# A change to a kernel

A Trainium2 kernel in raw Bass. Each change is traced through the code before it is run; then its result is given, and at the end why.

## The inputs

From the reference program:

~~~python
D_MODEL = 1024
BATCH = 1
SEQ = 512
DEPTH = 1
HEAD_DIM = 64
N_HEADS_NSA = 8
N_KV_NSA = 2
GROUP_NSA = N_HEADS_NSA // N_KV_NSA
N_HEADS_FOX = 8
MIX_WIDTH = (N_HEADS_NSA + N_HEADS_FOX) * HEAD_DIM
NSA_Q_W = N_HEADS_NSA * HEAD_DIM
NSA_KV_W = N_KV_NSA * HEAD_DIM
FOX_W = N_HEADS_FOX * HEAD_DIM
PROJ_SIZES = (NSA_Q_W, NSA_KV_W, NSA_KV_W, NSA_KV_W, NSA_KV_W, NSA_KV_W, NSA_KV_W,
              3 * N_HEADS_NSA, FOX_W, FOX_W, FOX_W, N_HEADS_FOX)
IN_WIDTH = sum(PROJ_SIZES)
D_FF = 2816
D_PLE = 256
ROPE_THETA = 500000.0
ROT_DIM = HEAD_DIM // 4
CMP_BLOCK = 32
CMP_STRIDE = 16
CMP_HIDDEN = 256
SEL_BLOCK = 64
SEL_TOPK = 16
WINDOW = 512
NSA_Q_BLOCK = 32
FOX_Q_BLOCK = 128
FORCED_SCORE = 1e6
EPS = 1e-6
NEG = -1e30
N_META = 16
HGRN_HEADS = 8
HGRN_EXPAND = 128
HGRN_FDIM = HGRN_HEADS * HGRN_EXPAND
HGRN_VDIM = D_MODEL
HGRN_HEAD_V = HGRN_VDIM // HGRN_HEADS
CONV_DIM = D_MODEL
CONV_WIDTH = 3
FFN_CONV_WIDTH = 3
CHUNK = 64
IN_TOTAL = sum(IN_SIZES)
def setup_inputs(seed=0):
    out = dict(first_inputs(seed))
    for name, value in second_inputs(seed + 1).items():
        if name != "x":
            out[name + "_2"] = value
    return out
def setup_inputs(seed=0):
    import zlib
    import numpy as np
    out = dict(_drawn_inputs(seed))
    spreads = {}
    factors = {'q_norm_nsa': 2.757,
     'k_norm_cmp': 3.819,
     'k_norm_slc': 5.796,
     'k_norm_win': 6.628,
     'cmp_pos_k': 8.0,
     'cmp_pos_v': 3.469,
     'ffn2_norm': 3.491,
     'ple_gate_norm': 6.872,
     'ple_norm': 2.844,
     'lb_param_2': 8.0,
     'attn_norm_w_2': 4.246,
     'hgrn_norm_w_2': 61.747,
     'ffn_norm_w_2': 26.692,
     'ffn_conv_b_2': 40.075,
     'final_norm_w_2': 7.79}
    for name, (base, spread) in spreads.items():
        noise = np.random.default_rng([zlib.crc32(name.encode()), seed]).standard_normal(out[name].shape)
        drawn = base * np.exp(spread * noise) if base else spread * noise
        out[name] = jnp.asarray(drawn.astype(out[name].dtype))
    for name, factor in factors.items():
        out[name] = (out[name] * factor).astype(out[name].dtype)
    return out
~~~

## The kernel

This version passes the check below. Parts that the changes do not touch are left out, as marked.

~~~python
from contextlib import ExitStack
import concourse.bass as bass
from concourse import mybir
F32 = mybir.dt.float32
F32R = mybir.dt.float32r
BF16 = mybir.dt.bfloat16
U8 = mybir.dt.uint8
ACT = mybir.ActivationFunctionType
ALU = mybir.AluOpType
AX_X = mybir.AxisListType.X
P = 128
D = 1024
KD = D // P
S = 512
M = 16
T = M + S
TT = S // P
F = 2816
FT = F // P
# ... lines 20 to 26 left out
HB = T // 2
HS = S // 2
# ... lines 29 to 35 left out
LEVELS = 9
# ... lines 37 to 42 left out
PATTERN = "DD" + "SSSSSSSSD" * 2
# ... lines 44 to 49 left out
W_PLP = W_UP2 + 22
# ... lines 51 to 54 left out
W_DN3 = W_UP3 + 22
# ... lines 56 to 70 left out
    for t, rows in enumerate(ROWS):
        at = 0
# ... lines 73 to 82 left out
def used_count(u):
    return 1 + 2 * (u + 1) + 6 * sum(u >= w for w in (W_IN1 - 1 - PHANTOM, W_PLP, W_PLG - 1 - PHANTOM, W_DN3 + 10))
# ... lines 85 to 96 left out
        self.conv = "C" in pattern
        self.kinds = ["open"] * 2 + [KINDS[c] for c in pattern] + ["embed"] * embed + ["down"] * (FT // 2)
        self.end = first + len(self.kinds)
        self.sevens = [first + o for o, k in enumerate(self.kinds) if k == "seven"]
        self.downs = [first + o for o, k in enumerate(self.kinds) if k == "down"]
        self.at, pos = {}, PIECES // 2 * (first % 2)
# ... lines 103 to 118 left out
FFNS = (Ffn(0, W_UP1, PATTERN), Ffn(1, W_UP2, PATTERN, 1, PATTERN.count("S")),
# ... lines 120 to 224 left out
def build(nc, a, out):
    ctx = ExitStack()
    with ctx:
# ... lines 228 to 234 left out
        def at(name, shape, off, dt=F32):
            return nc.alloc_sbuf_tensor_at(name, shape, dt, offset=base + off)
# ... lines 237 to 242 left out
        XN = area(2 * KD * T * 4)
# ... lines 244 to 250 left out
        TMP = area(4 * T * 4)
        tmp = at("tmp", [P, 4, T], TMP)
        ident = sb("ident", [P, P])
# ... lines 254 to 265 left out
        ones1 = sb("ones1", [P, 1])
        epsc = sb("epsc", [P, 1])
# ... lines 268 to 272 left out
        std = sb("std", [P, 112])
        rstd = sb("rstd", [P, 112])
# ... lines 275 to 279 left out
        AR = area(2 * FT * S * 4)
# ... lines 281 to 288 left out
        acth2 = at("acth2", [P, 4, 2, S], AR + 45056, F32R)
        actl2 = at("actl2", [P, 4, 2, S], AR + 61440, F32R)
# ... lines 291 to 314 left out
        otok = at("otok", [P, TT, D], XN + 4096)
# ... lines 316 to 322 left out
        osq = at("osq", [P, S], XN)
# ... lines 324 to 333 left out
        eT = at("eT", [P, KD, T], XN + KD * T * 4)
# ... lines 335 to 342 left out
        V = at("V", [P, TT + 1, D], AR + 50688)
# ... lines 344 to 348 left out
        Am = at("Am", [M, VH, M], AM)
        fold = at("fold", [P, 64], AM)
        Amx = at("Amx", [P, 2, S], COS)
        vmeta = [at("vmeta0", [M, UC], HEADONES), at("vmeta1", [M, UC], LEFT)]
        x_meta = at("x_meta", [P, KD, 48], LEFT + 1024, F32R)
        Tev = at("Tev", [P, 4224], AR + 16896)
# ... lines 355 to 361 stand in the diff
        def sem(name):
            return ctx.enter_context(nc.semaphore(name))
        const_in = sem("const_in")
        ident_in = sem("ident_in")
        masks_in = sem("masks_in")
        gains_in = sem("gains_in")
# ... lines 368 to 390 left out
        tiles_done = sem("tiles_done")
# ... lines 392 to 401 left out
        h_ready = sem("h_ready")
        sq_ready = sem("sq_ready")
        sq_added = sem("sq_added")
        ssq_done = sem("ssq_done")
        std_ready = sem("std_ready")
        rstd_ready = sem("rstd_ready")
# ... lines 408 to 417 left out
        actl_done = sem("actl_done")
# ... lines 419 to 509 left out
        fT = sem("fT")
        hg_ready = sem("hg_ready")
        f_ready = [sem("f_ready0"), sem("f_ready1")]
        block = ctx.enter_context(nc.Block())
        def col(name, c=0, n=1):
            t, r = column(name, c)
            return cols[:, t, r:r + n]
        def w_view(buf, slot, kt):
            return buf[:, slot, :].rearrange("p (k n) -> p k n", k=kt)
        whi_f = whi[:].rearrange("p s n -> p (s n)")
        wlo_f = wlo[:].rearrange("p s n -> p (s n)")
        def piece(buf, f, u, j, n=1):
            s0 = f.slot(u, j) * PIECE
            return buf[:, s0:s0 + n * PIECE]
        def block_of(buf, f, u, j):
            return piece(buf, f, u, j).rearrange("p (k n) -> p k n", k=4)
# ... lines 526 to 528 left out
        def freed(f, u, j):
# ... lines 530 to 532 left out
            if f.kind(v) == "down" and i < 2:
                return tiles_done, used_count(v - 1) + (4 if f.side(v) == 10 else 1)
            return tiles_done, used_count(v)
        def rounded_piece(f, u, j):
            last = {"seven": HI_ORDER[-1], "direct": 3, "conv": 3, "down": 2}[f.kind(u)]
            return (hi_ready, u + 1) if j >= last else (piece_hi, PIECE_HI[u, j])
        def split_piece(f, u, j):
            if (u, j) in PIECE_REST:
                return piece_rest, PIECE_REST[u, j]
            last = LO_ORDER[-1] if f.kind(u) == "seven" else 3
            return (lo_ready, u + 1) if j == last else (piece_lo, PIECE_LO[u, j])
# ... lines 544 to 547 left out
        def pairs(buf, lo_, hi_, w, g=None):
            x = buf if g is None else buf[:, HG * g:HG * (g + 1)]
# ... lines 550 to 557 left out
        def k_update(lv, g):
            end = M + S // 2 if lv == LEVELS - 2 else T
            k2 = pairs(K, M, end, 1 << lv, g)[:, :, :, 0, :]
            n = end - M >> lv + 1
            return k2, block_decays(lv, g)[:, :, 0:n, 1].unsqueeze(3).to_broadcast([P, HG, n, 1 << lv])
        SSQ, RB, EB = 7, 6, 5
        def rb_view(whole):
# ... lines 565 to 570 stand in the diff
                src = src.flatten_outer_dims()
            if len(src.shape) == 2:
                src = src.rearrange("a b -> (a b)")
            return src.rearrange("(a b) -> a b", b=P)
        @block.sync
        def _(sp):
            def const(dst, src):
                sp.dma_start(dst, src).then_inc(const_in, 16)
            sp.dma_start(ident[:], a["k_ident"]).then_inc(ident_in, 16)
# ... lines 580 to 597 left out
            for name in HEAD_ROWS:
                for half in range(2):
                    sp.dma_start(rows_t[r:r + 1, 2, half * HD:(half + 1) * HD], a[name]).then_inc(rows_in, 16)
# ... lines 601 to 618 left out
            def ffn(f, wa, wb, wd, beside=None):
                gate, up_ = col_unit(wa), col_unit(wb) if isinstance(wb, str) else wb
                rows = a[wd][0].rearrange("(u k p) n -> p u k n", p=P, k=2)
# ... lines 622 to 640 left out
            def cmp_weights(n, half):
                w1_in = a[("cmp_k_w1", "cmp_v_w1")[n]][0].rearrange("(k p) n -> p k n", p=P)
                sp.dma_start(w1[:, n, 8 * half:8 * half + 8], w1_in[:, 8 * half:8 * half + 8]).then_inc(cmp_in[n], 16)
            for u in range(4):
                load(W_IN1 + u, (s + u) % 2, KD, w(u * UC))
            sp.wait_ge(h_ready, 2 * KD)
# ... lines 647 to 680 left out
            for i in range(TT):
                sp.wait_ge(f_ready[0], i + 1)
                sp.wait_ge(f_ready[1], i + 1)
                sp.dma_start(out[0, i * P:(i + 1) * P, :], y_tok[:, i, :]).then_inc(stored, 16)
            sp.wait_ge(stored, 16 * TT)
        @block.gpsimd
        def _(pool):
# ... lines 688 to 709 left out
            def down_lo(f, u):
                rows = raw[:, u % 2, :].rearrange("p (e n) -> p e n", e=2)
# ... lines 712 to 812 left out
        def _(act):
# ... lines 814 to 821 left out
            def square_of(m, n, src, c0, total=3):
                if n > total:
                    act.wait_ge(sq_added, (KD - 1) * m + n - total)
                nc.scalar.activation(tmp[:, n % total if n else total, c0:T], src, ACT.Square).then_inc(sq_ready, 1)
            def root(m, first, at_=0):
                act.wait_ge(ssq_done, m + 1)
                nc.scalar.activation(std[:, at_ + first:at_ + 5], ps[:, SSQ, at_ + first:at_ + 5], ACT.Sqrt, bias=epsc[:, 0:1],
                                     scale=1.0 / D).then_inc(std_ready, 1)
            def rounded(w, n, dst, gain, c0):
                act.wait_ge(h_ready, KD * w + n + 1)
                nc.scalar.activation(dst[:, n, c0:T], h[:, n, c0:T], ACT.Copy, scale=col(gain, n)).then_inc(xh_ready, 1)
# ... lines 833 to 835 left out
            def seven_hi(f, u, j):
# ... lines 837 to 843 left out
                nc.scalar.activation(block_of(whi_f, f, u, j), src, ACT.Copy).then_inc(hi_ready if j == HI_ORDER[-1] else piece_hi, 1)
            def direct_hi(f, u, j):
                act.wait_ge(raw_in[u % 2], raw_count(u))
                act.wait_ge(*freed(f, u, j))
                nc.scalar.activation(piece(whi_f, f, u, j), raw[:, u % 2, j * PIECE:(j + 1) * PIECE], ACT.Copy).then_inc(piece_hi if j < 3 else hi_ready, 1)
            def down_hi(f, u, c):
                rows = raw[:, u % 2, :].rearrange("p (e n) -> p e n", e=2)
# ... lines 851 to 854 left out
                done.then_inc(hi_ready if c else piece_hi, 1 + PHANTOM if c and u == f.end - 1 and not f.conv else 1)
            def embed_hi(f, u):
                act.wait_ge(raw_in[u % 2], raw_count(u))
                act.wait_ge(*freed(f, u, 3))
                nc.scalar.activation(piece(whi_f, f, u, 0, 4), raw[:, u % 2, :], ACT.Copy).then_inc(hi_ready, 1)
            def xf_of(n, gain):
                nc.scalar.activation(xf[:, n, :], h[:, n, M:T], ACT.Copy, scale=col(gain, n)).then_inc(xf_ready, 1)
# ... lines 862 to 865 left out
            def silu_pair(f, i):
# ... lines 867 to 869 left out
                else:
                    act.wait_ge(gate_scaled, FT * f.g + 2 * i + 2)
                    src = tmp[:, 0:2, M:T]
                nc.scalar.activation(tmp[:, 0:2, M:T], src, ACT.Silu).then_inc(gate_done, 2)
            def acth_pair(f, d):
                act.wait_ge(up_scaled, FT * f.g + 2 * d + 2)
                if d < 3:
                    act.wait_ge(piece_done, PIECE_DONE[f.sevens[-1], (1, 2, 4)[d]])
                else:
                    act.wait_ge(tiles_done, used_count(f.downs[d - 4] if d >= 4 else f.sevens[-1]))
                nc.scalar.activation(acth2[:, d % 4], act_f[:, 2 * d:2 * d + 2, :], ACT.Copy).then_inc(acth_done, 2)
# ... lines 881 to 889 left out
            def up_period(f, i):
# ... lines 891 to 909 left out
                elif after in ("direct", "conv"):
# ... lines 911 to 916 left out
            def ffn(f, gain, first=None, between=None):
# ... lines 918 to 925 left out
                for i in range(2, UPS):
# ... lines 927 to 931 left out
                    if f.conv and i == UPS - 2:
                        acth_pair(f, 0)
                        acth_pair(f, 1)
                if not f.conv:
                    acth_pair(f, 0)
                    acth_pair(f, 1)
                for c in range(2):
                    down_hi(f, f.downs[0], c)
                if between is not None:
                    between()
                for d in range(11):
                    if d + 2 < 11:
                        acth_pair(f, d + 2)
# ... lines 945 to 950 stand in the diff
                nc.scalar.activation(p_f[:], ps[:, b:b + 2, :], ACT.Copy).then_inc(ph_ready, 1)
                act.wait_ge(ph_ready, 1)
                nc.scalar.activation(p_h[:], p_f[:], ACT.Copy).then_inc(ph_ready, 1)
            def square(first, tile):
                for u in range(4):
# ... lines 956 to 964 left out
            def piece_of(slot, c):
                d = slice(c * LO_PIECE, (c + 1) * LO_PIECE)
                return nc.scalar.activation(whi[:, slot, d], raw[:, slot, d], ACT.Copy)
            for n in range(KD):
                act.wait_ge(h_ready, n + 1)
                nc.scalar.activation(xh[:, n, M:T], ps[:, X_BANK[n], :], ACT.Copy, scale=col("ffn1_norm", n)).then_inc(xh_ready, 1)
# ... lines 971 to 983 left out
            for n in range(KD):
                square_of(0, n, h[:, n, M:T], M)
# ... lines 986 to 989 left out
            root(0, 1)
# ... lines 991 to 1007 left out
            def head_square_of(n):
# ... lines 1009 to 1012 left out
                nc.scalar.activation(tmp[:, 0, 0:S], uT[:, t, :], ACT.Square).then_inc(usq, 1)
            def head_std(n):
# ... lines 1015 to 1017 left out
                nc.scalar.activation(tmp[:, 1, 0:S], ps[:, SUM_BANK, :], ACT.Sqrt, bias=epsc[:, 0:1], scale=1.0 / HD).then_inc(ustd, 1)
# ... lines 1019 to 1039 left out
            def fox_values(b):
                act.wait_ge(tiles_done, tile0(W_IN1) + 12 + 8 + b + 1)
                for i in range(2 * (b % 2), 2 * (b % 2) + 2):
                    nc.scalar.activation(vtok[:, i, 2 * P + b // 2 * UC:2 * P + (b // 2 + 1) * UC], ps[:, b, i % 2 * UC:(i % 2 + 1) * UC],
                                         ACT.Copy, scale=rstd[:, 1 + i:2 + i]).then_inc(vf_ready, 1)
# ... lines 1045 to 1186 left out
            def diagonals(b):
                for half in range(2):
                    nc.scalar.activation(diag[:, half, BLOCKS[b], :], ident[:], ACT.Copy,
                                         scale=rstd[:, 2 * b + half:2 * b + half + 1]).then_inc(diag_made, 1)
# ... lines 1191 to 1243 left out
            def gate_q(i, hi_next):
# ... lines 1245 to 1256 left out
                nc.scalar.activation(K[:, heads, :], Fg[:, heads, :], ACT.Copy, scale=-1.0, bias=1.0).then_inc(k_made, 1)
# ... lines 1258 to 1297 left out
            for p in range(1, HALVES + 1):
                if p % 2 == 0:
# ... lines 1300 to 1305 left out
                    nc.scalar.activation(tmp[:, j, C0:T], src, ACT.Sigmoid).then_inc(sig_done, 1)
# ... lines 1307 to 1317 left out
            for n in range(2, 4):
                with act.Fori(0, 4) as i:
                    if n == 3:
                        for j in range(2, 4):
                            act.wait_ge(p2_lin, 16 * n + 4 * i + j + 1)
                            nc.scalar.activation(tmp[:, j:j + 1, C0:T], tmp[:, j:j + 1, C0:T], ACT.Sigmoid).then_inc(sig_done, 1)
# ... lines 1324 to 1329 left out
            def meta_rest(u):
                act.wait_ge(tiles_done, used_count(W_IN2 + 32 + u))
# ... lines 1332 to 1334 left out
            def meta_values(u):
                act.wait_ge(vm_added, u + 1)
                for n in range(2 * u, 2 * u + 2):
                    r = 32 * (n % 4)
                    nc.scalar.activation(Vm[r:r + M, n // 4, :], V[0:M, 0, n * P:(n + 1) * P], ACT.Copy, scale=rstd[0:M, 0:1]).then_inc(vm_spread, 1)
# ... lines 1340 to 1345 left out
            def head_squares(n):
                act.wait_ge(o2_mm, n + 1)
                for i in range(TT):
                    nc.scalar.activation(hsqs[:, n, M + i * P:M + (i + 1) * P], ps[:, HEAD_BANK[n % 4], i * P:(i + 1) * P], ACT.Square,
                                         accum_out=std[:, 40 + 4 * n + i:41 + 4 * n + i]).then_inc(hsq, 1)
                act.wait_ge(hsq, TT * (n + 1))
                nc.scalar.activation(std[:, 4 * n:4 * n + 4], std[:, 40 + 4 * n:44 + 4 * n], ACT.Sqrt, bias=epsc[:, 0:1],
                                     scale=1.0 / P).then_inc(hstd, 1)
# ... lines 1354 to 1356 left out
            for n in range(VH + 4):
                if n in range(1, VH + 1):
                    head_squares(n - 1)
                if n == 1:
                    act.wait_ge(meta_mm, 1)
                    nc.scalar.activation(rbs[:, 0:P], ps[:, 5, 0:P], ACT.Square).then_inc(meta_sq, 1)
                if n == 2:
                    act.wait_ge(meta_mm, 2)
                    nc.scalar.activation(rbs[:, P:2 * P], ps[:, 5, P:2 * P], ACT.Sqrt, bias=epsc[:, 0:1], scale=1.0 / P).then_inc(meta_sq, 1)
                if n >= 4:
                    out_rounded(n - 4)
            act.wait_ge(xl_ready, 7 * KD)
            square(W_OUT2, lambda n: pass_on(6, 5, n, xh, "ffn_norm_w_2", 0))
            root(6, 0)
# ... lines 1371 to 1388 stand in the diff
                dve.wait_ge(xh_ready, KD * v + n + 1)
                nc.vector.scalar_tensor_tensor(lo_part[:, n, c0:T], h[:, n, c0:T], col(gain, n), hi_part[:, n, c0:T].bitcast(F32),
                                               ALU.mult, ALU.subtract).then_inc(xl_ready, 1)
            def add_square(m, n, c0, total=3):
                dve.wait_ge(sq_ready, KD * m + n + 1)
                if n > 1:
                    dve.wait_ge(sq_added, (KD - 1) * m + n - 1)
                nc.vector.tensor_tensor(tmp[:, total, c0:T], tmp[:, total, c0:T], tmp[:, n % total, c0:T], ALU.add).then_inc(sq_added, 1)
            def rsqrt(m, first, at_=0):
                dve.wait_ge(std_ready, m + 1)
                nc.vector.reciprocal(rstd[:, at_ + first:at_ + 5], std[:, at_ + first:at_ + 5]).then_inc(rstd_ready, 1)
# ... lines 1400 to 1408 left out
            def seven_sum(f, u, j):
                out_ = block_of(wsum_f, f, u, j)
                dve.wait_ge(*freed(f, u, j))
                if j == 1:
                    dve.wait_ge(raw_in[u % 2], raw_count(u))
                    x, y, op = raw_block(u, 0, 1), raw_block(u, 1, 1), ALU.add
# ... lines 1415 to 1423 left out
            def seven_rest(f, u, j):
                if (u, j) in PIECE_REST:
                    dve.wait_ge(*rounded_piece(f, u, j))
                    src = raw_block(u, *RAW_OF[j]) if j in RAW_OF else block_of(wsum_f, f, u, j)
                    nc.vector.tensor_tensor(block_of(wlo_f, f, u, j), src, block_of(whi_f, f, u, j).bitcast(F32), ALU.subtract).then_inc(piece_rest, 1)
# ... lines 1429 to 1443 left out
            def seven_begun(f, u):
# ... lines 1445 to 1447 left out
                nc.vector.tensor_tensor(q[:, 1, :], q[:, 1, :], q[:, 2, :], ALU.add).then_inc(seven_step, 1)
                dve.wait_ge(piece_done, PIECE_DONE[u, 3])
                if f.conv:
                    dve.wait_ge(gate_done, FT * f.g + 2 * ((u - f.first) // 2) + 2)
                rows_free(f, u)
                nc.vector.tensor_tensor(out_rows(f, u)[:, 0, 0:HS], ps[:, b + 1, 0:HS], q[:, 0, :], ALU.add).then_inc(seven_step, 1)
            def rows_free(f, u):
                if u - f.first >= 2:
                    dve.wait_ge(prod_done, FT * f.g + 2 * ((u - f.first) // 2))
            def out_rows(f, u):
                return tmp[:, 2:4, 0:S] if (u - f.first) % 2 else tmp[:, 0:2, M:T]
            def seven_taken(f, u):
# ... lines 1460 to 1463 left out
                dve.wait_ge(tiles_done, used_count(u))
                s0 = dst[:, 0, HS:HS + 1]
                cross = bass.AP(tensor=s0.tensor, offset=s0.offset, ap=[s0.ap[0], [T - HS, 2], [1, HS]])
                nc.vector.tensor_tensor(cross, ps[:, b + 2:b + 4, 0:HS], q[:, 3, :].unsqueeze(1).to_broadcast([P, 2, HS]), ALU.add).then_inc(seven_step, 1)
                dve.wait_ge(seven_step, 4 * v + 1)
                nc.vector.tensor_tensor(dst[:, 1, HS:S], ps[:, b, 0:HS], q[:, 1, :], ALU.add).then_inc(seven_step, 1)
# ... lines 1470 to 1472 left out
            def gate_taken(f, u):
# ... lines 1474 to 1477 left out
                for j in range(2):
                    dve.wait_ge(tiles_done, used_count(u - 1) + j + 1)
                    nc.vector.tensor_tensor(dst[:, j], ps[:, b + j, :], rbs[:, M:T], ALU.mult).then_inc(gate_scaled, 1)
            def conv_taken(f, u):
# ... lines 1482 to 1484 left out
                for j in range(2):
                    dve.wait_ge(tiles_done, used_count(u - 1) + j + 1)
                    nc.vector.tensor_tensor(tmp[:, j, C0:T].rearrange("p (a b) -> p a b", a=2), ps[:, 2 * j:2 * j + 2, 0:258],
                                            rbs[:, C0:T].rearrange("p (a b) -> p a b", a=2), ALU.mult).then_inc(conv_in, 1)
                for j in range(2):
# ... lines 1490 to 1493 left out
                    nc.vector.tensor_scalar(y, at_[:, M:T], tap[2], cols[:, t, r + 2 * p + j:r + 2 * p + j + 1], ALU.mult, ALU.add).then_inc(conv_step, 1)
                    for k in (1, 0):
                        dve.wait_ge(conv_step, s0 + 2 - k)
                        nc.vector.scalar_tensor_tensor(y, at_[:, M - 2 + k:T - 2 + k], tap[k], y, ALU.mult, ALU.add).then_inc(conv_step, 1)
# ... lines 1498 to 1569 left out
            def ffn_down(u_last, scale, rest=None):
                for n in range(KD):
                    dve.wait_ge(tiles_done, used_count(u_last - 1) + n + 1)
                    nc.vector.scalar_tensor_tensor(h[:, n, M:T], ps[:, n, :], scale, h[:, n, M:T],
                                                   ALU.mult, ALU.add).then_inc(h_ready, 1)
                    if rest is not None and n:
                        rest(n - 1)
                if rest is not None:
                    rest(KD - 1)
# ... lines 1579 to 1738 left out
            def last_norm(s):
                t = NORMED[13]
                if s in LAST_NORM[:TT]:
                    j = LAST_NORM.index(s)
                    piece = tmp[:, 1, j * P:(j + 1) * P]
# ... lines 1744 to 2001 left out
            for n in range(2, 4):
                with dve.Fori(0, 4) as i:
# ... lines 2004 to 2011 left out
                    if n == 2:
                        for j in range(2):
                            scaled(t2[j], j, rb4)
                        for j in range(2):
# ... lines 2016 to 2025 left out
                            nc.vector.scalar_tensor_tensor(y1, tmp[:, j:j + 1, C0:T - 1], wc(1), y1, ALU.mult, ALU.add).then_inc(p2_step, 1)
                            dve.wait_ge(p2_step, s0 + 2)
                            y2 = YB[:, bass.ds(2 * i + j, 1), C0 + 2:T]
                            nc.vector.scalar_tensor_tensor(y2, tmp[:, j:j + 1, C0:T - 2], wc(0), y2, ALU.mult, ALU.add).then_inc(p2_free, 2)
                    if n == 3:
                        for j in range(2):
                            scaled(t2[j], j)
                        for j in range(2):
                            scaled(t2[2 + j], 2 + j)
                            dve.wait_ge(p2_lin, l0_ + 2 + j)
                            nc.vector.tensor_tensor(tile(YB, j), tile(YB, j), tmp[:, j:j + 1, C0:T], ALU.mult).then_inc(p2_free, 1)
                        for j in range(2):
                            dve.wait_ge(sig_done, 32 + 2 * i + j + 1)
                            dve.wait_ge(p2_free, f0 + j + 1)
                            nc.vector.tensor_tensor(tile(YB, j), tile(YB, j), tmp[:, 2 + j:3 + j, C0:T], ALU.mult).then_inc(p2_free, 1)
            for buf in (GA, YB):
                nc.vector.memset(buf[:, :, 0:C0], 0.0).then_inc(q_zero, 1)
            dve.wait_ge(q_zero, 5)
            dve.wait_ge(meta_sel, len(META_LEVELS))
            nc.vector.tensor_scalar(Am[:], Am[:], rstd[0:M, 0:1], None, ALU.mult).then_inc(am_scaled, 1)
            dve.wait_ge(a_spread, 2)
            for u in range(4):
                dve.wait_ge(tiles_done, used_count(W_IN2 + 32 + u))
                dve.wait_ge(vm_copied, u + 1)
                f = slice(u * UC, (u + 1) * UC)
                nc.vector.tensor_tensor(V[0:M, 0, f], ps[0:M, 3 * (u % 2), 0:UC], vmeta[u % 2][:], ALU.add).then_inc(vm_added, 1)
                nc.vector.tensor_tensor(V[:, 1:5, f],
                                        ps[:, 3 * (u % 2):3 * (u % 2) + 3, :].rearrange("p b c -> p (b c)")[:, UC:5 * UC].rearrange("p (i c) -> p i c", i=4),
                                        rstd[:, 1:5].unsqueeze(2).to_broadcast([P, 4, UC]), ALU.mult).then_inc(vev, 1)
            def head_scaled(n):
                r = rstd[:, 64 + 4 * n:68 + 4 * n]
                dve.wait_ge(hstd, n + 1)
                nc.vector.reciprocal(r, std[:, 4 * n:4 * n + 4]).then_inc(hrstd, 1)
# ... lines 2059 to 2061 left out
            def head_gated(n):
                gain = col("hgrn_norm_w_2")
# ... lines 2064 to 2066 left out
                nc.vector.tensor_tensor(GA[:, n, :], GA[:, n, :], YB[:, n, :], ALU.add).then_inc(normed, 1)
# ... lines 2068 to 2070 left out
            def meta_gated():
                gain = col("hgrn_norm_w_2")
                heads = lambda x: x.rearrange("p (n m) -> p n m", n=VH)
                dve.wait_ge(meta_sq, 2)
                nc.vector.reciprocal(rbs[:, 2 * P:3 * P], rbs[:, P:2 * P]).then_inc(meta_step, 1)
# ... lines 2076 to 2088 left out
            for n in range(KD):
                dve.wait_ge(tiles_done, tile0(W_OUT2) + n + 1)
                nc.vector.tensor_tensor(halves(h[:, n, C0:T]), halves(h[:, n, C0:T]), bank2(OUT2_PAIR[n], C0), ALU.add).then_inc(h_ready, 1)
                rest_of(7, n, xh, xl, "ffn_norm_w_2", 0)
                if n:
                    add_square(6, n, 0)
# ... lines 2095 to 2106 stand in the diff
            def products(j, e, slot, xs, splits, banks, k):
                wh, wl = w_view(whi, slot, KD), w_view(wlo, slot, KD)
                for q, (w, x) in enumerate(((wh, xs[0]), (wl, xs[0]), (wh, xs[1]))):
                    for c0, n, b in splits:
                        last = mm(ps[:, j * banks + b, 0:n], w[:, k, e * P:(e + 1) * P], x[:, k, c0:c0 + n],
                                  start=(k == 0 and q == 0), stop=(k == KD - 1 and q == 2))
# ... lines 2113 to 2120 left out
            def pair(u, p, free, ready=None, banks=1, splits=(WHOLE, WHOLE), between=None, xs=X):
                for half in range(2):
                    if half and between is not None:
                        between()
                    pe.wait_ge(lo_ready, u + half + 1)
                    for e in range(2):
                        j = 2 * half + e
                        if free is not None:
                            free(j)
                        tile_mm(j, e, (p + half) % 2, xs, splits[half], banks, ready if j == 0 else None)
# ... lines 2131 to 2157 left out
            def norm_sums(m, x_only, at_=0, total=3):
                c0s = [0] * (not x_only) + [M + i * P for i in range(TT)]
                f = at_ + (1 if x_only else 0)
                pe.wait_ge(sq_added, (KD - 1) * (m + 1))
                for i, c0 in enumerate(c0s):
                    last = mm(ps[:, SSQ, f + i:f + i + 1], tmp[:, total, c0:c0 + P], ones1[:], start=True, stop=True)
                last.then_inc(ssq_done, 1)
            def norm_spread(m, x_only, at_=0, bank=RB):
                pe.wait_ge(rstd_ready, m + 1)
                spread(lambda i: rstd[:, at_ + i:at_ + i + 1], x_only, bank).then_inc(rb_done, 1)
            def spread(colof, x_only, bank):
# ... lines 2169 to 2173 left out
                for i in range(TT):
                    c = M + i * P
                    while c < M + (i + 1) * P:
                        b = c // HB
                        end = min(M + (i + 1) * P, (b + 1) * HB)
# ... lines 2179 to 2183 left out
            def banks_free(f, i):
# ... lines 2185 to 2189 left out
                else:
                    pe.wait_ge(prod_done if q % 2 else gate_scaled, FT * f.g + 2 * (q // 2) + 2)
            def direct(f, i):
# ... lines 2193 to 2202 left out
                for k in range(KD):
                    if k % 2 == 0:
                        pe.wait_ge(*split_piece(f, u, k // 2))
# ... lines 2206 to 2213 left out
            def conv(f, i):
                u = f.first + i
                banks_free(f, i)
                for k in range(KD):
                    if k % 2 == 0:
                        pe.wait_ge(*split_piece(f, u, k // 2))
                    for e in range(2):
                        c = k % 2 * UC + e * P
                        for q, (w, x) in enumerate(((whi_f, xh), (wlo_f, xh), (whi_f, xl))):
                            for c0, n, b in CONV:
                                last = mm(ps[:, 2 * e + b, 0:n], piece(w, f, u, k // 2)[:, c:c + P], x[:, k, c0:c0 + n],
# ... lines 2225 to 2228 left out
            def seven(f, i):
# ... lines 2230 to 2234 left out
                x_part = lambda row, half: [x[:, 4 * row:4 * row + 4, M + half * HS:M + (half + 1) * HS] for x in X]
                s_part = lambda n: (sumh[:, n], suml[:, n])
                moving = (x_part(0, 0), s_part(0), s_part(1), x_part(1, 0), s_part(2), x_part(1, 1), s_part(3))
                for j in range(7):
                    pe.wait_ge(*split_piece(f, u, j))
# ... lines 2240 to 2243 left out
                    wh, wl = block_of(whi_f, f, u, j), block_of(wlo_f, f, u, j)
                    xs = moving[j]
                    out_ = ps[:, b + (0, 2, 3, 1, 0, 2, 3)[j], 0:HS]
                    for c in range(4):
                        for q, (w, x) in enumerate(((wh, xs[0]), (wl, xs[0]), (wh, xs[1]))):
                            last = mm(out_, w[:, c, :], x[:, c, :], start=(j < 4 and c == 0 and q == 0), stop=(c == 3 and q == 2),
                                      skip_group_check=True)
                    if j < 6:
                        last.then_inc(piece_done, 1)
                    else:
                        last.then_inc(tiles_done, 2)
            def ups(f):
                for i in range(2, UPS):
                    {"seven": seven, "direct": direct, "conv": conv}[f.kind(f.first + i)](f, i)
# ... lines 2258 to 2266 stand in the diff
                        for n in range(4 * c, 4 * c + 4):
                            if d == 0:
                                bank_free(n)
                            for e in range(2):
# ... lines 2271 to 2281 stand in the diff
                return lambda e: pe.wait_ge(h_ready, KD * w + 5 + e)
            pe.wait_ge(ident_in, 16)
            pe.wait_ge(gain1_in, 16)
            nc.tensor.transpose(ps[:, 1, 0:KD], rows_t[0:KD, 0, :], ident[0:KD, 0:KD]).then_inc(colsT, 1)
            def x_turned(c):
                pe.wait_ge(x_in[c], 16)
                for n in range(2 * c, 2 * c + 2):
                    if n >= 6:
                        pe.wait_ge(xl_ready, n - 5)
                    for i in range(TT):
                        last = nc.tensor.transpose(ps[:, X_BANK[n], i * P:(i + 1) * P], x_tok[:, i, n * P:(n + 1) * P], ident[:])
# ... lines 2293 to 2295 left out
            mm(ps[:, 0, 0:1], ident[:], ones1[:], start=True, stop=True).then_inc(tiles_done, 1)
# ... lines 2297 to 2309 left out
            second_unit(0, 0, lambda: norm_sums(0, True), lambda: norm_spread(0, True), at_=(6, 4))
# ... lines 2311 to 2313 left out
            for t in range(3):
                nc.tensor.transpose(ps[:, 4, t * P:t * P + NROWS[t]], rows_t[0:NROWS[t], t, :], ident[0:NROWS[t], 0:NROWS[t]])
            for n in range(KD):
                last = nc.tensor.transpose(ps[:, 4, 384 + n * M:384 + (n + 1) * M], meta_tok[:, n * P:(n + 1) * P], ident[0:M, 0:M])
            last.then_inc(metaT, 1)
            ups(FFNS[0])
            downs(FFNS[0], last_taken(FFNS[0]))
            s = W_IN1 % 2
            opening(W_IN1, s, 1, after_down(1), lambda: norm_sums(1, True), lambda: norm_spread(1, True), at_=(5, 2))
# ... lines 2323 to 2340 left out
            def fox_values(b):
# ... lines 2342 to 2345 left out
                wh, wl = w_view(whi, u % 2, KD), w_view(wlo, u % 2, KD)
# ... lines 2347 to 2352 left out
            def square_sum(n):
# ... lines 2354 to 2356 left out
                mm(ps[:, SUM_BANK, :], headones[:], tmp[:, 0, 0:S], start=True, stop=True).then_inc(ussq, 1)
# ... lines 2358 to 2570 left out
            wh, wl = [piece(w, f, W_PLP, 0, 4).rearrange("p (k n) -> p k n", k=2) for w in (whi_f, wlo_f)]
# ... lines 2572 to 2591 left out
            def level_products(lv, g):
# ... lines 2593 to 2607 left out
                elif lv == 5:
                    if g:
                        pe.wait_ge(lev_cp, copy_count(5, 0))
                    for n in heads:
                        for a_ in range(2):
                            for q in range(4):
                                half, par = q // 2, q % 2
# ... lines 2615 to 2653 left out
            for p in range(1, HALVES + 1):
                t, half = divmod(p - 1, 2)
# ... lines 2656 to 2682 left out
            for u in range(4):
# ... lines 2684 to 2687 left out
                wh, wl = w_view(whi, slot, KD), w_view(wlo, slot, KD)
# ... lines 2689 to 2737 left out
            for n in range(VH + 2):
# ... lines 2739 to 2751 left out
                if n == 1:
                    pe.wait_ge(lo_ready, W_OUT2 + 1)
                    pe.wait_ge(meta_sq, 1)
                    mm(ps[:, 5, P:2 * P], ones1[:, 0:1].to_broadcast([P, P]), rbs[:, 0:P], start=True, stop=True).then_inc(meta_mm, 1)
# ... lines 2756 to 2771 left out
            for n in range(2, KD):
                if n % 2 == 0:
                    pe.wait_ge(lo_ready, W_OUT2 + n // 2 + 1)
                if n >= 4:
                    pe.wait_ge(h_ready, 5 * KD + (4 if n == 5 else n - 3))
                for k in range(KD):
                    last = out2_products(n, k)
                last.then_inc(tiles_done, 1)
            opening(W_UP3, W_UP3 % 2, 7, after_square(5), lambda: norm_sums(6, False), lambda: norm_spread(6, False),
# ... lines 2781 to 2799 stand in the diff
       "ffn2_wu", "ffn2_wd", "ple_gate_norm", "ple_w_gate", "ple_w_proj", "ple_norm", "meta_tokens_2",
       "lb_param_2", "attn_norm_w_2", "w_in_2", "hgrn_norm_w_2", "conv_w_2", "w_out_2", "ffn_norm_w_2", "w_up_2",
       "ffn_conv_w_2", "ffn_conv_b_2", "w_down_2", "final_norm_w_2"]
def constants():
    import numpy as np
# ... lines 2805 to 2810 left out
    half = rot_dim // 2
# ... lines 2812 to 2815 left out
    for b in range(0, P, HD):
        for j in range(half):
            turn[b + half + j, b + j] = -1.0
            turn[b + j, b + half + j] = 1.0
            for d in (j, half + j):
# ... lines 2821 to 2851 left out
~~~

## The check

Each version is built for the chip and then run in the instruction-level simulator with its race detector on. The run must end, and the outputs must be finite and agree with the reference within bounds. A version can fail by a data race, a semaphore race, a deadlock, NaN or inf, wrong values, a read of memory that it has not written, or a refusal by the build. The simulator fills memory that was never written with NaN and refuses most reads of bytes that still belong to an earlier tile.

## Change 1, to the kernel above

~~~diff
--- before.py
+++ after.py
@@ -355,7 +355,8 @@
         Tod = at("Tod", [P, 4 * T], TMP)
         hs = at("hs", [P, VH, T], XN)
         hsqs = at("hsqs", [P, VH, T], XN + KD * T * 4)
-        hgain = at("hgain", [P, KD, S], XN)
+        gains_d = at("gains_d", [P, KD, P], XN)
+        late_squares = at("late_squares", [P, 4, S], XN + KD * P * 4)
         y_tok = at("y_tok", [P, TT, D], AR + 4096)
         assert place["end"] <= SLAB, place["end"]
         ps = ctx.enter_context(nc.psum_tensor("ps", [P, 8, 512], F32))
@@ -565,6 +566,11 @@
             return ps[:, RB, :] if whole else ps[:, RB:RB + 2, 0:HB]
         def halves(ap):
             return ap.rearrange("p (a b) -> p a b", a=2)
+        def half_of(buf, n, half):
+            return buf[:, 2 * n:2 * n + 2, M + half * HS:M + (half + 1) * HS]
+        def square_at(n, half):
+            x = late_squares[:, n, :] if half else tmp[:, n - 1 if n else 3, 0:S]
+            return x.rearrange("p (a b) -> p a b", a=2)
         def row_source(name):
             src = a[name]
             if len(src.shape) > 2:
@@ -945,6 +951,10 @@
                     if d + 1 < 11:
                         for c in range(2):
                             down_hi(f, f.downs[d + 1], c)
+                    if f.conv and d == 3:
+                        act.wait_ge(tiles_done, used_count(f.downs[0] - 1))
+                        for n in range(KD):
+                            nc.scalar.activation(gains_d[:, n, :], ident[:], ACT.Copy, scale=col("final_norm_w_2", n)).then_inc(hg_ready, 1)
             def embedding_turned():
                 act.wait_ge(pT_done, 1)
                 b = 4 * (EMBED_AT % 2) + 2
@@ -1371,18 +1381,25 @@
             def root_ahead():
                 nc.scalar.activation(warm[:, 3:4], epsc[:], ACT.Sqrt)
             ffn(FFNS[2], "ffn_norm_w_2", between=root_ahead)
-            for n in range(KD):
-                act.wait_ge(h_ready, 7 * KD + n + 1 - KD)
-                if n == KD - 1:
-                    square_of(7, n, h[:, n, M:T], M)
-                nc.scalar.activation(hgain[:, n, :], h[:, n, M:T], ACT.Copy, scale=col("final_norm_w_2", n)).then_inc(hg_ready, 1)
-                if n < KD - 1:
-                    square_of(7, n, h[:, n, M:T], M)
-            root(7, 1)
-            act.wait_ge(rstd_ready, 8)
-            for i in range(TT):
+            def token_root(half):
+                act.wait_ge(ssq_done, 8 + half)
+                nc.scalar.activation(std[:, 1 + 2 * half:3 + 2 * half], ps[:, 4 + 2 * half, 0:2], ACT.Sqrt, bias=epsc[:, 0:1],
+                                     scale=1.0 / D).then_inc(std_ready, 1)
+            def left_out(i):
                 act.wait_ge(fT, i + 1)
-                nc.scalar.activation(y_tok[:, i, 0:S], ps[:, i, :], ACT.Copy, scale=rstd[:, 1 + i:2 + i]).then_inc(f_ready[0], 1)
+                act.wait_ge(rstd_ready, 8 + i // 2)
+                nc.scalar.activation(y_tok[:, i, 0:S], ps[:, 2 * i, :], ACT.Copy, scale=rstd[:, 1 + i:2 + i]).then_inc(f_ready[0], 1)
+            for half in range(2):
+                for n in range(4):
+                    if half and n == 3:
+                        token_root(0)
+                    act.wait_ge(h_ready, 6 * KD + 4 * half + n + 1)
+                    nc.scalar.activation(square_at(n, half), half_of(h, n, half), ACT.Square).then_inc(sq_ready, 1)
+            left_out(0)
+            left_out(1)
+            token_root(1)
+            left_out(2)
+            left_out(3)
         @block.vector
         def _(dve):
             def rest_of(v, n, hi_part, lo_part, gain, c0):
@@ -2095,12 +2112,36 @@
             rsqrt(6, 0)
             keep_spread(6, False)
             ffn(FFNS[2])
-            ffn_down(W_DN3 + 10, 1.0, lambda n: add_square(7, n, M) if n else None)
-            rsqrt(7, 1)
-            dve.wait_ge(rstd_ready, 8)
-            for i in range(TT):
-                dve.wait_ge(fT, TT + i + 1)
-                nc.vector.tensor_scalar(y_tok[:, i, S:2 * S], ps[:, 4 + i, :], rstd[:, 1 + i:2 + i], None, ALU.mult).then_inc(f_ready[1], 1)
+            def row_added(half, n):
+                rows = half_of(h, n, half)
+                dve.wait_ge(tiles_done, used_count(W_DN3 + 9) + KD * half + 2 * n + 2)
+                nc.vector.tensor_tensor(rows, ps[:, 2 * n:2 * n + 2, half * HS:(half + 1) * HS], rows, ALU.add).then_inc(h_ready, 1)
+            def half_square(half, n):
+                dve.wait_ge(sq_ready, 7 * KD + 4 * half + n + 1)
+                if n > 1:
+                    dve.wait_ge(sq_added, 7 * (KD - 1) + 3 * half + n - 1)
+                nc.vector.tensor_tensor(square_at(0, half), square_at(0, half), square_at(n, half), ALU.add).then_inc(sq_added, 1)
+            def token_scale(half):
+                dve.wait_ge(std_ready, 8 + half)
+                nc.vector.reciprocal(rstd[:, 1 + 2 * half:3 + 2 * half], std[:, 1 + 2 * half:3 + 2 * half]).then_inc(rstd_ready, 1)
+                dve.wait_ge(rstd_ready, 8 + half)
+            def right_out(i):
+                dve.wait_ge(fT, i + 1)
+                nc.vector.tensor_scalar(y_tok[:, i, S:2 * S], ps[:, 2 * i + 1, :], rstd[:, 1 + i:2 + i], None, ALU.mult).then_inc(f_ready[1], 1)
+            for half in range(2):
+                for n in range(4):
+                    row_added(half, n)
+                    if n > 1:
+                        half_square(half, n - 1)
+                    if half and n == 0:
+                        half_square(0, 3)
+            token_scale(0)
+            half_square(1, 3)
+            right_out(0)
+            right_out(1)
+            token_scale(1)
+            right_out(2)
+            right_out(3)
         @block.tensor
         def _(pe):
             mm = nc.tensor.matmul
@@ -2258,9 +2299,10 @@
             def last_taken(f):
                 return lambda n: banks_free(f, UPS + n // 4) if n % 4 == 0 else None
             def downs(f, bank_free):
-                for d in range(11):
+                for d in range(10 if f.conv else 11):
                     u = f.downs[d]
                     end = d == 10
+                    whole = end or f.conv and d == 9
                     for c in range(2):
                         pe.wait_ge(*split_piece(f, u, 2 * c + 1))
                         pe.wait_ge(actl_done, FT * f.g + 2 * d + 2)
@@ -2271,11 +2313,39 @@
                                 wh, wl = piece(whi_f, f, u, 2 * c + e), piece(wlo_f, f, u, 2 * c + e)
                                 for q, (w, x) in enumerate(((wh, acth2), (wl, acth2), (wh, actl2))):
                                     last = mm(ps[:, n, :], w[:, n % 4 * P:(n % 4 + 1) * P], x[:, d % 4, e, :],
-                                              start=(d == 0 and e == 0 and q == 0), stop=(end and e == 1 and q == 2))
+                                              start=(d == 0 and e == 0 and q == 0), stop=(whole and e == 1 and q == 2))
                             if end:
                                 last.then_inc(tiles_done, 1 + 2 * PHANTOM if n == KD - 1 and not f.conv else 1)
                         if not end:
                             last.then_inc(tiles_done, 1)
+            def last_rows(f):
+                u, d = f.downs[10], 10
+                pe.wait_ge(actl_done, FT * f.g + 2 * d + 2)
+                for half in range(2):
+                    cut = slice(half * HS, (half + 1) * HS)
+                    for n in range(KD):
+                        if half == 0 and n % 4 == 0:
+                            pe.wait_ge(*split_piece(f, u, n // 2 + 1))
+                        for e in range(2):
+                            wh, wl = [piece(w, f, u, n // 4 * 2 + e)[:, n % 4 * P:(n % 4 + 1) * P] for w in (whi_f, wlo_f)]
+                            for q, (w, x) in enumerate(((wh, acth2), (wl, acth2), (wh, actl2))):
+                                last = mm(ps[:, n, cut], w, x[:, d % 4, e, cut], start=False, stop=True, skip_group_check=True)
+                        last.then_inc(tiles_done, 1)
+            def token_sums(half):
+                pe.wait_ge(sq_added, 7 * (KD - 1) + 3 * half + 3)
+                pe.wait_ge(h_ready, 6 * KD + 7 + half)
+                for i in range(2):
+                    for e in range(2):
+                        last = mm(ps[:, 4 + 2 * half, i:i + 1], square_at(0, half)[:, e, i * P:(i + 1) * P], ones1[:], start=(e == 0), stop=(e == 1))
+                last.then_inc(ssq_done, 1)
+            def token_rows(i):
+                pe.wait_ge(h_ready, 6 * KD + i + 5)
+                if i >= 2:
+                    pe.wait_ge(std_ready, 6 + i)
+                for n in range(KD):
+                    last = mm(ps[:, 2 * i + n // 4, n % 4 * P:(n % 4 + 1) * P], h[:, n, M + i * P:M + (i + 1) * P], gains_d[:, n, :],
+                              start=True, stop=True)
+                last.then_inc(fT, 1)
             def after_down(w):
                 return lambda e: pe.wait_ge(h_ready, KD * w + 1 + e)
             def after_square(w):
@@ -2781,19 +2851,14 @@
                     2, (CONV, WHOLE), (rb_ready, 6))
             ups(FFNS[2])
             downs(FFNS[2], last_taken(FFNS[2]))
-            def turned_gain(e, i):
-                for c in range(4):
-                    last = nc.tensor.transpose(ps[:, 4 * e + i, c * P:(c + 1) * P], hgain[:, 4 * e + c, i * P:(i + 1) * P], ident[:])
-                last.then_inc(fT, 1)
-            pe.wait_ge(hg_ready, 4)
-            for i in range(TT):
-                turned_gain(0, i)
-            norm_sums(7, True)
+            last_rows(FFNS[2])
+            token_sums(0)
             pe.wait_ge(hg_ready, KD)
-            for i in range(TT - 1):
-                turned_gain(1, i)
-            pe.wait_ge(rstd_ready, 8)
-            turned_gain(1, TT - 1)
+            token_rows(0)
+            token_rows(1)
+            token_sums(1)
+            token_rows(2)
+            token_rows(3)
 _IN = ["x", "p", "ffn1_norm", "ffn1_wg", "ffn1_wu", "ffn1_wd", "mix_norm", "w_in", "b_forget", "q_norm_nsa",
        "k_norm_cmp", "k_norm_slc", "k_norm_win", "cmp_pos_k", "cmp_pos_v", "cmp_k_w1", "cmp_k_w2", "cmp_v_w1",
        "cmp_v_w2", "q_norm_fox", "k_norm_fox", "out_norm_nsa", "out_norm_fox", "w_out", "ffn2_norm", "ffn2_wg",
~~~

### Trace

1. The hunks in order.
- Names: `hgain` goes. `gains_d` [P,8,128] comes at XN, `late_squares` [P,4,512] at XN+4096.
- Helpers `half_of` and `square_at` give [P,2,256] views of `h`, `tmp` and `late_squares`.
- ACT `ffn`: at `d == 3` of the conv FFN, eight diagonals go into `gains_d` with `hg_ready`.
- ACT tail: half-wise squares, `token_root`, `left_out`; banks 4 and 6 for sums, bank 2i for output.
- DVE tail: `row_added`, `half_square`, `token_scale`, `right_out`; bank 2i+1 for output.
- PE: `downs` stops at d = 9 for conv. `last_rows`, `token_sums` and `token_rows` are new, with `tiles_done`, `ssq_done` and `fT`.
- PE tail: the `turned_gain` calls are replaced.

2. Space. XN has 2·8·528·4 = 33792 bytes. `gains_d` takes 0..4096 and `late_squares` 4096..12288, so both fit. `y_tok` is unchanged.

3. Are the XN bytes free when written? The conv products read `xh`. ACT first does `act.wait_ge(tiles_done, used_count(f.downs[0] - 1))`, which comes after all up units. DVE's reads of `xh` in `rest_of` precede the `xl` that those products use. `late_squares` is written later on ACT, behind the same wait. `gains_d` is fully written from `ident[:]`, 128 columns per n, and `token_rows` is behind `hg_ready` ≥ 8. Closed.

4. `tmp` in the first half: n=0 uses `tmp[:, 3]`, n=1..3 use `tmp[:, 0..2]`. Can a conv temporary be live? ACT waits `h_ready` ≥ 49; DVE's first `row_added` waits for last-row tiles; PE issued those after `actl_done` ≥ FT·g+22, so every activation pair exists and its `tmp` reads are over. Closed.

5. `tiles_done`. For d = 0..9, each c adds 1, so unit 9 ends at B = `used_count(W_DN3 + 9)`. `last_rows` adds one per n: half 0 reaches B+8, half 1 B+16. `row_added(0,0)` waits B+2 (tiles 0, 1), `(0,3)` B+8, `(1,0)` B+10, `(1,3)` B+16. Each matches the bank pair 2n, 2n+1. The old total of 8 for this unit served its reader, which is replaced; no unit follows, so no printed `freed` wait can be misled.

6. Accumulation. d = 0 starts each bank, d = 9 stops it through `whole`. `last_rows` adds with `start=False`, `skip_group_check=True`; all 512 columns' bits are set by then, and no other start touches the banks in between. With e = 0, 1 and three products, each half gets its full d = 10 term. Weights: n//4·2+e gives pieces 0..3. The waits are on `split_piece` 1 at n=0 and 3 at n=4, the same as 2c+1. Half 1 reuses them with nothing overwriting them.

7. Does PE write a bank that DVE is reading? `row_added(0,0)` reads `ps[:, 0:2, 0:256]`; PE in half 1 writes `ps[:, 0, 256:512]` with no wait on `h_ready`. The bytes are disjoint, and columns 0..255 are finished. The Trainium skill (PSUM page) says that two engines in one bank and quadrant at the same time collide even at disjoint columns. No semaphore excludes this. In time: DVE starts on banks 0, 1 after tile 1, while PE has six more tiles of six 256-column matmuls before it returns to bank 0. At 256/2.4 ns each, that is over 3.8 µs. The DVE read is about 0.66 µs by the VectorE cycle table. For banks 6, 7 the gap from B+8 to half 1's tile 6 is again six tiles. The `half_square(0,1)` in front waits for a square of about the same length. So the accesses do not meet in expected time, yet only timing keeps them apart. This stays an open risk.

8. `h_ready` stands at 48 before the tail; half 0 gives 49..52, half 1 53..56. ACT waits 48+4·half+n+1, matching each row. `token_rows(0)` waits 53: banks 0, 1 drained in both halves. i=1: 54, i=2: 55, i=3: 56. `token_sums(0)` waits 55, so bank 4 is drained in both halves before its start clears bits; `token_sums(1)` waits 56 for bank 6. Rows 2 and 3 also wait `std_ready` 8 and 9, after the roots have read banks 4 and 6. Closed.

9. Squares. `sq_ready` goes 57..60, then 61..64; `half_square` waits 56+4·half+n+1. `sq_added` starts at 49: half 0 gives 50, 51, 52. The third, issued after `row_added(1,0)`, waits 51. Half 1: the add at n=2 waits 53, at n=3 waits 54, ending at 55. The three adds of half 0 all come before the first of half 1, so the counts mean what they say. PE waits 52 and 55.

10. Deadlock? ACT does squares (1,0), (1,1), (1,2), then `token_root(0)`. That needs `token_sums(0)`: `sq_added` 52 and `h_ready` 55. DVE reaches `row_added(1,2)` needing only squares up to (0,3). Next come (1,1) and (1,2), whose squares precede the root. `token_scale(0)` needs `std_ready` 8, then `half_square(1,3)` needs 64, issued by ACT right after the root. PE does rows 0 and 1, then sums(1) on 55. ACT needs `fT` 1, 2 and `rstd_ready` 8, then `ssq_done` 9. PE's rows(2) needs `std_ready` 8, rows(3) 9. DVE's `token_scale(1)` follows `right_out(1)`, which needs `fT` 2. No cycle.

11. Values. The sum is [P,2,256]: e holds tiles of parity e, four n added; `token_sums` adds e=0 and e=1 into column i, so all 1024 features count once. `start=(e == 0)` for i=1 clears bits only after column 0 is complete. The root writes `std[:, 1:3]`, then `3:5`. `token_rows` computes h tokenwise times diag(gain), features n·128 landing in bank 2i+n//4. `left_out` takes features 0..511 and `right_out` 512..1023, both scaled by `rstd[:, 1+i]` behind `rstd_ready` 8+i//2 or the DVE's own wait. Correct.

12. Legality and neighbours. DVE has at most one PSUM tensor input; its operands are fp32; matmul outputs stay within a bank. The ACT/DVE output reads use separate banks 2i and 2i+1. `y_tok` is written after `actl_done` for all pairs, and the store's waits on both `f_ready` still count 1..4.

13. Weighing. Counts, values, slots and progress all close. The riskiest new access is `row_added(0,n)` against half 1 of `last_rows` in the same bank. The bytes are disjoint and six tiles of PE work lie between, but no wait does; a check that demands ordering per bank would report a data race. The printed lines give no byte overlap, so a pass is the likelier forecast.

Verdict before the run: it passes the check (chance of passing: 68 in 100).

### Result

The version failed with a data race.

~~~text
PsumBankConflict: PSUM bank conflict (core 0): PE WRITE(ps) and the earlier DVE READ(ps) both use PSUM bank 0, partitions 0-31, and nothing orders them: the earlier instruction is DVE instruction #1663 and engine PE is only synchronized with DVE instructions through #1662.
Prior Instruction I-8596 : DVE TensorTensor wait:S[tiles_done]>=339 out=[dt.float32@h_49_set+16:[[4224, 128], [528, 2], [1, 256]]] in=[dt.float32@ps_set:[[4096, 128], [512, 2], [1, 256]], dt.float32@h_49_set+16:[[4224, 128], [528, 2], [1, 256]]] op=AluOpType.add  update:S[h_ready]++1
Current Instruction I-23639 :  PE Matmult out=[dt.float32@ps_set+256:[[4096, 128], [1, 256]]] in=[dt.float32r@acth2_90_set+2304:[[4096, 128], [1, 256]], dt.float32r@whi_53_set+2048:[[4096, 128], [1, 128]]] start_tensor_calc=False stop_tensor_calc=True tile_size=(128, 128) tile_position=(0, 0) 
~~~

## Trying a fix

Step 7 found this. DVE #1663, waiting `tiles_done` >= 339 (B+2), is `row_added(0, 0)`; the PE Matmult at `ps_set+256` is half 1 of `last_rows` in bank 0. Half 1 must wait for `h_ready` 49..52, one count per bank pair.

~~~diff
--- before.py
+++ after.py
@@ -2327,4 +2327,6 @@
                         if half == 0 and n % 4 == 0:
                             pe.wait_ge(*split_piece(f, u, n // 2 + 1))
+                        if half and n % 2 == 0:
+                            pe.wait_ge(h_ready, 6 * KD + n // 2 + 1)
                         for e in range(2):
                             wh, wl = [piece(w, f, u, n // 4 * 2 + e)[:, n % 4 * P:(n % 4 + 1) * P] for w in (whi_f, wlo_f)]
~~~

Each pair of banks is now drained of half 0 before half 1 writes it. The awaited `row_added(0, n)` needs only half 0 tiles and squares, so no cycle arises. Later `h_ready` increments come from DVE after the counted ones. Banks 4 and 6 keep their waits at 55 and 56. The remaining risk is a second fault hidden behind this one, chiefly in the reuse of XN or `tmp`, where some readers are left out. Chance of passing: 86 in 100.

The patched version passed the check.

The run confirms that the added wait ends the conflict and that no second fault shows in the check; the patched version was not run on a chip. The patch cures the fault. It gives up PE starting half 1 on a bank pair before DVE has drained it, and keeps the split. A single wait for `h_ready` ≥ 52 before half 1 would also serve, with more order than needed.

## Why change 1 failed

The rule that decides is the one in the Trainium skill's PSUM page: guard by bank × quadrant, not by address. Before the change PE visited each bank once in the last unit, and the later `turned_gain` writes came behind `hg_ready`, which ACT raised only after `h_ready`.

On a chip, simultaneous access raises PSUM_COLLISION and can corrupt reads. About 3.8 µs of PE work lies between against a read near 0.66 µs, so an actual collision is uncertain (not run).

The trace in hindsight. Step 7 found the exact pair, wrote "No semaphore excludes this", then weighed durations. Step 13 turned that into a pass because "the printed lines give no byte overlap". The assumption was that disjoint bytes plus a timing margin satisfy a check for unordered accesses. Step 7 had already cited the bank rule, so a missing order between PE and DVE on one bank was enough, whatever the gap.

The recounts of `tiles_done`, `h_ready`, `sq_ready` and `sq_added` in steps 5, 8 and 9 hold. The patched version passed with those counts unchanged.

To carry over. When a matmul output is split into column halves so that another engine can drain one half early, check that PE's return to the same bank and quadrant waits for that drain. The same holds for any two of TensorE, VectorE and ScalarE that access one bank and quadrant, reads and writes alike. Disjoint columns or a long expected gap do not order the two engines there; accesses to different quadrants of a bank do not collide.
